# A change to a kernel

A Trainium2 kernel in raw Bass. Each change is traced through the code before it is run; then its result is given, and at the end why.

## The inputs

From the reference program:

~~~python
D_MODEL = 1024
BATCH = 1
SEQ = 512
DEPTH = 1
HEAD_DIM = 64
D_ATTN = D_MODEL // 2
D_RWKV = D_MODEL - D_ATTN
N_Q_HEADS = D_ATTN // HEAD_DIM
N_KV_HEADS = max(1, N_Q_HEADS // 4)
Q_PER_KV = N_Q_HEADS // N_KV_HEADS
D_KV = N_KV_HEADS * HEAD_DIM
WINDOW = 128
BLOCK = 128
N_BUCKETS = 32
MAX_DISTANCE = 128
N_RWKV_HEADS = D_RWKV // HEAD_DIM
LORA_DECAY = 64
LORA_ICLR = 64
LORA_GATE = 128
RWKV_COLS = 3 * D_RWKV + LORA_DECAY + LORA_ICLR + LORA_GATE
RWKV_SPLITS = (D_RWKV, 2 * D_RWKV, 3 * D_RWKV, 3 * D_RWKV + LORA_DECAY, 3 * D_RWKV + LORA_DECAY + LORA_ICLR)
D_IN = D_ATTN + 2 * D_KV + RWKV_COLS
D_FF = 4 * D_MODEL
CONV_WIDTH = 3
NORM_EPS = 1e-6
GN_EPS = 64e-5
NEG_INF = -1e30
DEPTH_2 = 2
ROT_DIM = HEAD_DIM // 4
ROPE_THETA = 500000.0
Q_BLOCK = 128
EPS = 1e-6
FOX_HEADS = D_MODEL // (2 * HEAD_DIM)
FOX_WIDTH = FOX_HEADS * HEAD_DIM
FOX_FGATE_BIAS = 3.0
DIFF_V_DIM = 2 * HEAD_DIM
DIFF_HEADS = D_MODEL // (2 * DIFF_V_DIM)
DSA_NOPE = HEAD_DIM - ROT_DIM
def setup_inputs(seed=0):
    out = dict(first_inputs(seed))
    for name, value in second_inputs(seed + 1).items():
        if name != "x":
            out[name + "_2"] = value
    return out
def setup_inputs(seed=0):
    import zlib
    import numpy as np
    out = dict(_drawn_inputs(seed))
    spreads = {}
    factors = {'norm_mix_post': 2.691,
     'norm_ffn_pre': 2.943,
     'norm_ffn_post': 3.988,
     'sinks': 4.297,
     'ln_x_g': 3.039,
     'attn_norm_2': 3.798,
     'ffn_norm_2': 4.288,
     'final_norm_2': 2.848,
     'ev_fgate_b_2': 5.496,
     'ev_lambda_q1_2': 3.653,
     'ev_lambda_k1_2': 2.684,
     'ev_subln_2': 7.25,
     'od_kv_norm_2': 8.0,
     'ffn_conv_b_2': 4.213}
    for name, (base, spread) in spreads.items():
        noise = np.random.default_rng([zlib.crc32(name.encode()), seed]).standard_normal(out[name].shape)
        drawn = base * np.exp(spread * noise) if base else spread * noise
        out[name] = __import__('jax').numpy.asarray(drawn.astype(out[name].dtype))
    for name, factor in factors.items():
        out[name] = (out[name] * factor).astype(out[name].dtype)
    return out
~~~

## The kernel

This version passes the check below. Parts that the changes do not touch are left out, as marked.

~~~python
from contextlib import ExitStack, contextmanager
import math
import numpy as np
import concourse.bass as bass
from concourse import mybir
ALU = mybir.AluOpType
ACT = mybir.ActivationFunctionType
AX = mybir.AxisListType
F32 = mybir.dt.float32
F32R = mybir.dt.float32r
P = 128
D = 1024
KD = D // P
S = 512
NT = S // P
HD = 64
NH = 8
# ... lines 18 to 85 left out
class Signal:
    def __init__(self, handle):
        self.h, self.n = handle, 0
    def by(self, ins):
        ins.then_inc(self.h, 1)
        self.n += 1
        return ins
class Chain:
    def __init__(self, eng, signal, turn=None):
        self.eng, self.s, self.turn = eng, signal, turn
    def __call__(self, ins):
        self.s.by(ins)
        self.eng.wait_ge(self.s.h, self.s.n if self.turn is None else self.turn + self.s.n)
# ... lines 99 to 102 left out
def _program(nc, a, out, whole):
    names = [0]
    def sb(ctx, name, shape, dt=F32, side=None):
        names[0] += 1
        tile = ctx.enter_context(nc.sbuf_tensor(f"{name}_{names[0]}", shape, dt, side=side))
        rest = -(-4 * math.prod(shape[1:]) // 32) * 32 % 128
        if rest:
            names[0] += 1
            ctx.enter_context(nc.sbuf_tensor(f"pad_{names[0]}", [P, (128 - rest) // 4], F32, side=side))
        return tile
    here, stale, clear = [], [], []
    def sig(name, kept=False):
        names[0] += 1
        h = clear.pop() if clear and not kept else whole.enter_context(nc.semaphore(f"{name}_{names[0]}"))
        if not kept:
            here.append(h)
        return Signal(h)
    @contextmanager
    def stage(params=None):
# ... lines 122 to 125 left out
            def _(pool):
                for h in old:
                    pool.sem_clear(h)
                if params:
                    params(pool)
# ... lines 131 to 134 left out
    bank = [banks[:, i, :] for i in range(8)]
    scratch = nc.dram_tensor("scratch", (NH, RLEN), F32, kind="Internal").ap()
    forgets = nc.dram_tensor("forgets", (NH, S), F32, kind="Internal").ap()
    whole.enter_context(nc.sbuf_tensor("first_pad", [P, 24], F32))
    xT = sb(whole, "xT", [P, KD, S])
    cst = sb(whole, "cst", [P, 3 * P])
    ident, ones, pair = (cst[:, i * P:(i + 1) * P] for i in range(3))
# ... lines 142 to 147 left out
    def open_feed():
        feed["scope"] = ExitStack()
        feed["hi"], feed["lo"] = (sb(feed["scope"], n, [P, KD, S], F32R, "right") for n in ("xhi", "xlo"))
        feed["acc"], feed["rs"] = (sb(feed["scope"], n, [P, S], F32, "right")[:, :] for n in ("acc", "rs"))
# ... lines 152 to 171 left out
    RAW, CUT, AHEAD = 2, 4, 2
    LOADED = RAW + AHEAD
# ... lines 174 to 177 left out
    w_hi, w_lo, w_used = (sig(n, True) for n in ("w_hi", "w_lo", "w_used"))
    def rows(w, r0, nr, c0, nc_=P):
        return w[r0:r0 + nr * P, bass.ds(c0, nc_)].rearrange("(k p) n -> p k n", p=P)
    def tile_of(w, c0, r0=0, nr=KD):
        return lambda slot: [(slot[:, 0:nr, :], rows(w, r0, nr, c0))]
# ... lines 183 to 187 left out
    wd, wod = a["od_w_in_2"][0], a["od_w_out_2"][0]
# ... lines 189 to 193 left out
    in_ev = [tile_of(we, c0) for c0 in [1544, 2056] + [2568 + 128 * m for m in range(4)] + [o + 128 * m for m in range(1, 4) for o in (1544, 2056)]
             + [1536] + [1024 + 128 * m for m in range(4)] + [o + 128 * m for m in range(4) for o in (0, 512)]]
    in_od = [tile_of(wd, 656 + 128 * m) for m in range(2)] + [twice(wd, 916), tile_of(wd, 912)] \
        + [tile_of(wd, 128 * m) for m in range(4)] + [twice(wd, 640), tile_of(wd, 512)] \
        + [tile_of(wd, 980 + 128 * m) for m in range(12)]
    def up_slots(w, ff, first, pairs):
        return [tile_of(w, o + 128 * (first + m)) for m in range(pairs) for o in (0, ff)]
    def down_slots(w, first, parts):
        return [tile_of(w, 128 * m, 128 * (first + k), n) for m in range(KD) for k, n in parts]
    PARTS1 = [(0, 8), (8, 8)]
    PARTS2 = [(0, 6), (6, 6), (12, 5), (17, 5)]
    plan = list(in1) + [tile_of(wo1, 128 * m) for m in range(8)]
    for ch in range(2):
        plan += up_slots(wu1, FF1, 16 * ch, 16) + down_slots(wd1, 16 * ch, PARTS1)
# ... lines 208 to 214 stand in the diff
        if s >= len(plan):
            return
        if s >= RAW:
            sp.wait_ge(w_lo.h, s - RAW + 1)
        for dst, src in plan[s](raw[s % RAW]):
            sp.dma_start(dst, src).then_inc(loaded[s % RAW].h, 16)
# ... lines 221 to 224 left out
    height = [plan[s_](raw[s_ % RAW])[0][0].shape[1] for s_ in range(len(plan))]
    def split_hi(act, s):
        if s >= len(plan):
            return
        act.wait_ge(loaded[s % RAW].h, arrived[s])
        if s >= CUT:
            act.wait_ge(w_used.h, s - CUT + 1)
        n = height[s]
        w_hi.by(act.activation(whi[s % CUT][:, 0:n, :], raw[s % RAW][:, 0:n, :], ACT.Copy))
    def lower(pool, b, c, n):
        return pool.tensor_tensor(wlo[c][:, 0:n, :], raw[b][:, 0:n, :], whi[c][:, 0:n, :].bitcast(F32), ALU.subtract)
    def split_lo(pool, s):
        if s >= len(plan):
            return
        pool.wait_ge(w_hi.h, s + 1)
        w_lo.by(lower(pool, s % RAW, s % CUT, height[s]))
    def three_passes(pe, acc, b, n, hi, lo, first, last, ready=None):
        for k in range(n):
            if ready:
                pe.wait_ge(ready.h, k + 1)
            pe.matmul(acc, whi[b][:, k, :], hi(k), start=first and k == 0, stop=False)
            pe.matmul(acc, whi[b][:, k, :], lo(k), start=False, stop=False)
            mm = pe.matmul(acc, wlo[b][:, k, :], hi(k), start=False, stop=last and k == n - 1)
        return mm
    act_chain, dve_chain = sig("act_chain", True), sig("dve_chain", True)
    def cst_dma(sp, dst, name, signal, rows_=P):
# ... lines 251 to 286 left out
    def setup():
        with ExitStack() as ctx:
            xin = sb(ctx, "xin", [P, NT, D])
            prow = sb(ctx, "prow", [P, P])
            sq = sb(ctx, "sq", [P, 2, S])
            hi, lo, acc = feed["hi"], feed["lo"], feed["acc"]
            s_x, s_p, turned, taken, packed = sig("s_x"), sig("s_p", True), sig("turned"), sig("taken"), sig("packed")
            squared, summed, uppered = sig("squared"), sig("summed"), sig("uppered")
# ... lines 295 to 301 left out
            def _(sp):
                sp.dma_start(cst[:, :], a["cst"][:, 0:3 * P]).then_inc(s_x.h, 16)
                sp.dma_start(xin[:, :, :], a["x"][0].rearrange("(t p) d -> p t d", p=P)).then_inc(s_x.h, 16)
                for s in range(LOADED):
                    load(sp, s)
            @block.tensor
            def _(pe):
                pe.wait_ge(s_p.h, 16 * len(rows_of))
                pe.wait_ge(s_x.h, 32)
                pe.transpose(bank[7][:, 0:NROW], prow[0:NROW, :], ident[0:NROW, 0:NROW]).then_inc(packed.h, 1)
                for k in range(KD):
# ... lines 313 to 316 left out
                    mm.then_inc(turned.h, 1)
            @block.vector
            def _(dve):
                dve.wait_ge(packed.h, 1)
                dve.tensor_copy(pcol[:, :], bank[7][:, 0:NROW]).then_inc(taken.h, 1)
                for k in range(KD + 1):
                    if k < KD:
                        dve.wait_ge(turned.h, k + 1)
                        dve.tensor_copy(xT[:, k, :], bank[k][:, :]).then_inc(taken.h, 1)
                    if k >= 1:
                        dve.wait_ge(taken.h, k + 1)
                        dve.wait_ge(uppered.h, k)
                        dve.scalar_tensor_tensor(lo[:, k - 1, :], xT[:, k - 1, :], col("norm_mix_pre", k - 1), hi[:, k - 1, :].bitcast(F32),
                                                 ALU.mult, ALU.subtract)
                    if k >= 2:
                        dve.wait_ge(squared.h, k)
                        if k >= 3:
                            dve.wait_ge(summed.h, k - 2)
                        dve.tensor_tensor(acc, acc, sq[:, (k - 1) % 2, :], ALU.add).then_inc(summed.h, 1)
            @block.scalar
            def _(act):
                for k in range(KD):
                    act.wait_ge(taken.h, k + 2)
                    act.activation(hi[:, k, :], xT[:, k, :], ACT.Identity, scale=col("norm_mix_pre", k)).then_inc(uppered.h, 1)
                    if k >= 3:
                        act.wait_ge(summed.h, k - 2)
                    act.activation(sq[:, k % 2, :] if k else acc, xT[:, k, :], ACT.Square).then_inc(squared.h, 1)
                for s in range(AHEAD):
                    split_hi(act, s)
    class Rstd:
# ... lines 347 to 351 left out
        def sums(self, pe, q, tile):
            for t in range(NT):
                x = t * self.n + q
                mm = pe.matmul(bank[self.base][:, x:x + 1], tile[:, t * P:(t + 1) * P], ones[:, 0:1], start=True, stop=True)
            return mm
# ... lines 357 to 367 left out
        def dve(self, dve):
            dve.wait_ge(self.ready.h, 1)
# ... lines 370 to 375 left out
    def norm(src, n, width, eps, finish, groups=1):
        with ExitStack() as ctx:
            sq = sb(ctx, "sq", [P, n, S])
            squared, added = sig("squared"), sig("added")
# ... lines 380 to 383 left out
            def _(act):
                for k in range(n):
                    squared.by(act.activation(sq[:, k, :], src(k), ACT.Square))
                rs.act(act)
            @block.tensor
            def _(pe):
                for q in range(groups):
                    if per > 1:
                        pe.wait_ge(added.h, (q + 1) * (per - 1))
                    else:
                        pe.wait_ge(squared.h, q + 1)
                    mm = rs.sums(pe, q, sq[:, q * per, :])
                rs.ready.by(mm)
                rs.pe(pe)
# ... lines 398 to 502 left out
        def __init__(self, ctx, cosT, sinT, banks_=(4, 5, 6)):
# ... lines 504 to 538 left out
    def project(n, dst, lead=None, side=None, post=None, before=None):
        s0 = state["s"]
# ... lines 541 to 546 left out
        with ExitStack() as ctx:
            def pool_part(pool):
# ... lines 549 to 560 left out
            def _(sp):
                side.sp(sp)
                for m in range(n):
                    load(sp, s0 + LOADED + m)
# ... lines 565 to 618 left out
    def project_out(oT, scale, mixed=None, make_side=None, nk=KD, halves=None):
        s0, n = state["s"], KD
        free, moved, uppered, squared, summed = (sig(x) for x in ("free", "moved", "uppered", "squared", "summed"))
        with ExitStack() as ctx:
            hi, lo = halves or (sb(ctx, "hi", [P, nk, S], F32R), sb(ctx, "lo", [P, nk, S], F32R))
            sq, acc = sb(ctx, "sq", [P, 2, S]), feed["acc"]
            lead = None if halves else Cut(oT, hi, lo, nk)
            side = make_side(ctx) if make_side else None
            def pool_part(pool):
                for m in range(n):
                    split_lo(pool, s0 + m + AHEAD)
            block = ctx.enter_context(stage(pool_part))
            @block.sync
            def _(sp):
                if side:
                    side.sp(sp)
                for m in range(n):
                    load(sp, s0 + LOADED + m)
# ... lines 637 to 687 left out
    def ffn(w_up, ff, w_down, conv, first, pairs, parts, func, add, acc_to, make_lead=None, tail=None):
# ... lines 689 to 901 left out
        def __init__(self, ctx, rows_, turned, widest, turned_width=None):
# ... lines 903 to 907 left out
        def __init__(self, ctx, units, s_banks, t_banks, o_banks, sink=None, lam=None, buffers=4, share=None):
# ... lines 909 to 977 left out
                    ins = dve.tensor_tensor_reduce(self.ex[u % self.NE][:, g, 0:w], bank[banks_[g]][:, 0:w], x["bias"][g], -HD ** -0.5,
                                                    3e38 if self.sink is None else x["nsink"][g], ALU.add, ALU.min, self.f(u, "neg", g))
# ... lines 980 to 1040 left out
            def _(pe):
                for i in range(at.U + 4):
                    at.pe(pe, i)
            @block.vector
            def _(dve):
                for i in range(at.U + 5):
                    at.dve(dve, i)
            @block.scalar
            def _(act):
                for i in range(at.U + 4):
                    at.act(act, i)
# ... lines 1052 to 1056 left out
            def _(pe):
                for n, (_, srcs) in enumerate(pairs):
                    if n >= 8:
                        pe.wait_ge(taken.h, n - 7)
                    for q, src in enumerate(srcs):
                        mm = pe.transpose(bank[n % 8][:, q * P:(q + 1) * P], src, ident)
                    mm.then_inc(flipped.h, 1)
            @block.vector
            def _(dve):
                for n, (dst, srcs) in enumerate(pairs):
                    dve.wait_ge(flipped.h, n + 1)
                    dve.tensor_copy(dst, bank[n % 8][:, 0:len(srcs) * P].rearrange("p (q c) -> p q c", q=len(srcs))).then_inc(taken.h, 1)
# ... lines 1069 to 1326 left out
                def _(sp):
                    sp.dma_start(wgu, a["w_gate_up"][0]).then_inc(got.h, 16)
# ... lines 1329 to 1349 left out
                def _(act):
                    for m in range(4):
                        act.wait_ge(gd.h, m + 1)
                        act.activation(sqd[:, m, :], dd[:, m, :], ACT.Square).then_inc(g1.h, 1)
                    act.wait_ge(g3.h, 1)
                    act.activation(st[:, 1, :], st[:, 0, :], ACT.Sqrt).then_inc(rooted.h, 1)
# ... lines 1356 to 1410 left out
        N, s0 = len(in1), state["s"]
# ... lines 1412 to 1425 left out
        tanhed, lifted, gates, scanned, squared, summed, bounded, rooted, inverted, spread, normed, bonus_in, bonus_sum, bonus, exped = (
            sig(x) for x in ("tanhed", "lifted", "gates", "scanned", "squared", "summed", "bounded", "rooted", "inverted", "spread",
                             "normed", "bonus_in", "bonus_sum", "bonus", "exped"))
        lead = Ready(ctx)
        block = ctx.enter_context(stage())
# ... lines 1431 to 1624 left out
    def even_mixer(oT, f):
        lam_init = 0.8 - 0.6 * math.exp(-0.3 * 0)
        N, OUT, s0 = len(in_ev), KD, state["s"]
        ROT, BV, AF, AV = [0, 1, 6, 7, 8, 9, 10, 11], 2, 12, 13
        DIFF, FOX, VB_TURN, VA_TURN, NORM = 8, 20, 7, 18, 18
        with ExitStack() as ctx:
            vta, vtb = (sb(ctx, n, [P, NT, 4, P]) for n in ("vta", "vtb"))
            ident_r, mask_r = (sb(ctx, n, [P, P], F32R)[:, :] for n in ("ident_r", "mask_r"))
# ... lines 1633 to 1640 left out
            hi2, lo2, hi1, lo1 = (sb(ctx, n, [P, 4, S], F32R) for n in ("hi2", "lo2", "hi1", "lo1"))
            of_a = [vta[:, t, :, :].rearrange("p m n -> p (m n)") for t in range(NT)]
            of_b = [vtb[:, t, :, :].rearrange("p m n -> p (m n)") for t in range(NT)]
            rt, crs, srs, sq = of_a[0:2], of_a[2], of_a[3], of_b
# ... lines 1645 to 1650 left out
            for h in range(4):
                for n in range(NT):
                    x = (n + 1) * P
                    first_units.append(dict(maps=[(bq[p0:p0 + HD, h, n * P:x], bk[p0:p0 + HD, h, 0:x]) for p0 in (0, HD)], w=x, mask=None,
                                            bias=[mask[:, S - x:S]] * 2, values=[[vtb[:, b, h, :]] for b in range(n + 1)], dst=ob[:, h, n * P:x]))
# ... lines 1656 to 1661 left out
            free, got, summed, exped, made, did, spreading, stored, vb_turned, vb_taken, va_turned, va_taken = (
                sig(n) for n in ("free", "got", "summed", "exped", "made", "did", "spreading", "stored", "vb_turned", "vb_taken", "va_turned", "va_taken"))
            copied, swapped, used, turned, squared, totalled, meaned, rooted, inverted, spread, finished, uppered, ready, added, risen = (
# ... lines 1665 to 1674 left out
            def pool_part(pool):
# ... lines 1676 to 1704 left out
            def _(pe):
# ... lines 1706 to 1741 left out
                def turn(t, src, b, signal):
                    for q in range(4):
                        mm = pe.transpose(bank[b][:, q * P:(q + 1) * P], src[:, q, t * P:(t + 1) * P], ident)
                    mm.then_inc(signal.h, 1)
# ... lines 1746 to 1874 left out
            def _(dve):
# ... lines 1876 to 1900 left out
                def lower2(k):
                    dve.wait_ge(risen.h, k + 1)
                    dve.tensor_tensor(lo2[:, k, :], oT[:, k, :], hi2[:, k, :].bitcast(F32), ALU.subtract)
# ... lines 1904 to 1910 left out
                for m in range(N):
# ... lines 1912 to 1942 left out
                    if m in (FOX + 1, FOX + 2):
                        for k in (2 * (m - FOX - 1), 2 * (m - FOX - 1) + 1):
                            dve.wait_ge(uppered.h, k + 1)
                            dve.tensor_tensor(lo1[:, k, :], ob[:, k, :], hi1[:, k, :].bitcast(F32), ALU.subtract).then_inc(ready.h, 1)
                for i in range(2 * (N - FOX), LAST):
# ... lines 1948 to 1951 left out
                    if 1 <= j <= OUT:
                        dve.wait_ge(w_used.h, s0 + N + j)
                        dve.tensor_tensor(xT[:, j - 1, :], bank_of(N + j - 1), xT[:, j - 1, :], ALU.add).then_inc(added.h, 1)
# ... lines 1955 to 1973 left out
    class Indexer(Side):
# ... lines 1975 to 1980 left out
            self.score, self.work = (sb(ctx, n, [P, NT - 1, S]) for n in ("score", "work"))
            self.part = sb(ctx, "part", [P, 3, S])
            self.top, self.cnt = sb(ctx, "top", [P, NT - 1, 8]), sb(ctx, "cnt", [P, NT - 1])
            self.iwt = sb(ctx, "iwt", [P, NT, 4])
            self.sq = sb(ctx, "sq", [P, S])
# ... lines 1986 to 1995 left out
        def first_pe(self, pe):
            for t in range(NT):
                mm = pe.transpose(bank[7][:, t * P:(t + 1) * P], self.ciw[:, t * P:(t + 1) * P], ident)
            mm.then_inc(self.turned.h, 1)
            for x, (n, h) in enumerate(self.order):
                if x >= 3:
                    pe.wait_ge(self.clipped.h, x - 2)
                p0 = h % 2 * HD
                pe.matmul(bank[4 + x % 3][:, 0:(n + 1) * P], self.iq[p0:p0 + HD, h // 2, n * P:(n + 1) * P], self.ik[p0:p0 + HD, 0:(n + 1) * P],
                          start=True, stop=True).then_inc(self.logit.h, 1)
        def first_act(self, act):
            for x, (n, h) in enumerate(self.order):
                act.wait_ge(self.logit.h, x + 1)
                if x >= 3:
                    act.wait_ge(self.added.h, x - 2)
                act.activation(self.part[:, x % 3, 0:(n + 1) * P], bank[4 + x % 3][:, 0:(n + 1) * P], ACT.Relu).then_inc(self.clipped.h, 1)
        def pe(self, pe, free, m):
# ... lines 2013 to 2017 left out
            if m == self.ckv_at + 2:
                pe.wait_ge(self.squared.h, 1)
                pe.matmul(bank[7][:, :], ones, self.sq[:, :], start=True, stop=True).then_inc(self.summed.h, 1)
        def act(self, act, m):
            if m == self.ckv_at + 2:
                act.wait_ge(self.scaled.h, self.ckv_at + 1)
                act.activation(self.sq[:, :], self.ckv, ACT.Square).then_inc(self.squared.h, 1)
            if m == 14:
                act.wait_ge(self.meaned.h, 1)
                act.activation(self.sq[:, :], self.part[:, 0, :], ACT.Sqrt).then_inc(self.rooted.h, 1)
        def dve(self, dve, chain, free):
            dve.memset(self.ukp[:, :, 0:ROT], 0.0)
            dve.wait_ge(self.turned.h, 1)
            chain(dve.tensor_scalar(self.iwt[:, :, :], bank[7][:, :].rearrange("p (t n) -> p t n", t=NT)[:, :, 0:4], 0.5, None, ALU.mult))
            tiles_ = [(n, slice(0, (n + 1) * P)) for n in range(1, NT)]
            for x, (n, h) in enumerate(self.order):
                w = (n + 1) * P
                sc, part = self.score[:, n - 1, 0:w], self.part[:, x % 3, 0:w]
# ... lines 2036 to 2038 left out
                else:
                    dve.wait_ge(self.added.h, x)
                    self.added.by(dve.scalar_tensor_tensor(sc, part, self.iwt[:, n, h:h + 1], sc, ALU.mult, ALU.add))
            dve.wait_ge(self.got.h, 80)
            dve.wait_ge(self.added.h, len(self.order))
            for n, _ in tiles_:
                x = self.score[:, n - 1, n * P:(n + 1) * P]
                ins = dve.tensor_tensor(x, x, self.future, ALU.add)
            chain(ins)
            rotations = {3: 0, 5: 1, 7: 2, 9: 3, 10: self.kr_at}
            for i in range(self.ROUNDS):
                for n, w in tiles_:
                    if i:
                        dve.wait_ge(self.struck.h, 3 * (i - 1) + n)
                    dve.max(self.top[:, n - 1, :], (self.work if i else self.score)[:, n - 1, w]).then_inc(self.found.h, 1)
# ... lines 2054 to 2059 left out
                if i == self.ROUNDS - 5:
                    dve.wait_ge(self.summed.h, 1)
                    dve.tensor_scalar(self.part[:, 0, :], bank[7][:, :], 1.0 / P, EPS, ALU.mult, ALU.add).then_inc(self.meaned.h, 1)
            dve.wait_ge(self.found.h, 3 * self.ROUNDS)
            def each(op):
                for n, w in tiles_:
                    ins = op(self.score[:, n - 1, w], self.work[:, n - 1, w], self.keep[:, n - 1, w], self.top[:, n - 1, 7:8],
                             self.cnt[:, n - 1:n])
                chain(ins)
# ... lines 2069 to 2071 left out
            each(lambda sc, wk, kp, thr, cnt: dve.tensor_scalar(sc, sc, thr, None, ALU.is_equal))
            each(lambda sc, wk, kp, thr, cnt: dve.tensor_tensor_scan(wk, sc, sc, 0.0, ALU.add, ALU.max))
            each(lambda sc, wk, kp, thr, cnt: dve.scalar_tensor_tensor(wk, wk, cnt, sc, ALU.is_le, ALU.mult))
            each(lambda sc, wk, kp, thr, cnt: dve.tensor_tensor(kp, kp, wk, ALU.add))
            each(lambda sc, wk, kp, thr, cnt: dve.tensor_scalar(kp, kp, -1.0, 1e30, ALU.add, ALU.mult))
            dve.wait_ge(self.rooted.h, 1)
            chain(dve.reciprocal(self.part[:, 1, :], self.sq[:, :]))
# ... lines 2079 to 2085 stand in the diff
                ckv, kr = sb(ds, "ckv", [P, 1, S]), sb(ds, "kr", [P, 1, S])
                ukp = sb(ds, "ukp", [P, NH, HD])
                wuv = sb(ds, "wuv", [P, NH, HD])
                future = sb(ds, "future", [P, P])
                keep = sb(ds, "keep", [P, NT - 1, S])
                with ExitStack() as pr:
                    iq, ik, ciw = sb(pr, "iq", [P, 2, S]), sb(pr, "ik", [P, S]), sb(pr, "ciw", [P, S])
                    with ExitStack() as c1:
# ... lines 2094 to 2096 left out
                    dsts = [cq[:, m, :] for m in range(4)] + [kr[:, 0, :], ckv[:, 0, :]] + [t[:, m, :] for t in (sq_, sk_, sv_) for m in range(4)]
# ... lines 2098 to 2102 left out
                with ExitStack() as c1:
# ... lines 2104 to 2106 left out
                    def _(pe):
                        for m in range(4):
                            pe.matmul(bank[m][:, :], ukp[:, 2 * m:2 * m + 2, :].rearrange("p h n -> p (h n)"), ckv[:, 0, :],
                                      start=True, stop=True).then_inc(made.h, 1)
                        for t in range(NT):
                            pe.matmul(bank[4 + t][:, :], ckv[:, 0, t * P:(t + 1) * P], wuv[:, :, :].rearrange("p h n -> p (h n)"),
                                      start=True, stop=True).then_inc(made.h, 1)
                    @block.vector
                    def _(dve):
                        for m in range(4):
                            dve.wait_ge(made.h, m + 1)
                            dve.tensor_copy(dk[:, m, :], bank[m][:, :]).then_inc(keyed.h, 1)
                        dve.wait_ge(keyed.h, 4)
                        for p0 in (0, HD):
                            dve.tensor_copy(dk[p0:p0 + ROT, :, :], kr[p0:p0 + ROT, 0:1, :].broadcast_to([ROT, 4, S]))
                    @block.scalar
                    def _(act):
                        for t in range(NT):
                            act.wait_ge(made.h, 4 + t + 1)
                            act.activation(dv[:, t, :, :].rearrange("p m n -> p (m n)"), bank[4 + t][:, :], ACT.Copy)
                units = []
                for m in range(NH // 2):
                    for n in range(NT):
                        w = (n + 1) * P
                        units.append(dict(maps=[(cq[p0:p0 + HD, m, n * P:w], dk[p0:p0 + HD, m, 0:w]) for p0 in (0, HD)], w=w, mask=None,
                                          bias=[future[:, :] if n == 0 else keep[:, n - 1, 0:w]] * 2,
# ... lines 2133 to 2238 stand in the diff
            turned, stored = sig("turned"), sig("stored")
            copied = [sig("copied_act"), sig("copied_dve")]
            rs_ = Rstd(ctx, 1, D, EPS, 7)
            block = ctx.enter_context(stage())
            @block.tensor
            def _(pe):
                rs_.ready.by(rs_.sums(pe, 0, feed["acc"]))
                for n in range(2 * NT):
# ... lines 2247 to 2249 left out
                    for m in range(4):
                        mm = pe.transpose(bank[n][:, m * P:(m + 1) * P], xT[:, 4 * q + m, t * P:(t + 1) * P], ident)
                    mm.then_inc(turned.h, 1)
            @block.scalar
            def _(act):
                rs_.act(act)
                act.wait_ge(rs_.inverted.h, 1)
                for n in range(0, 2 * NT, 2):
                    act.wait_ge(turned.h, n + 1)
                    act.activation(res[:, n // NT, n % NT, :], bank[n][:, :], ACT.Identity, scale=rs_.st[:, 2, n % NT:n % NT + 1]).then_inc(copied[0].h, 1)
            @block.vector
            def _(dve):
                rs_.dve(dve)
                dve.wait_ge(rs_.inverted.h, 1)
                for n in range(1, 2 * NT, 2):
                    dve.wait_ge(turned.h, n + 1)
                    dve.tensor_scalar(res[:, n // NT, n % NT, :], bank[n][:, :], rs_.st[:, 2, n % NT:n % NT + 1], None, ALU.mult)\
                       .then_inc(copied[1].h, 1)
            @block.sync
            def _(sp):
                for n in range(2 * NT):
                    q, t = n // NT, n % NT
                    sp.wait_ge(copied[n % 2].h, n // 2 + 1)
                    sp.dma_start(out[0][t * P:(t + 1) * P, q * 4 * P:(q + 1) * 4 * P], res[:, q, t, :]).then_inc(stored.h, 16)
                sp.wait_ge(stored.h, 16 * 2 * NT)
# ... lines 2275 to 2277 left out
    def layer_one():
        with ExitStack() as rw:
# ... lines 2280 to 2284 left out
            with ExitStack() as at:
                qT, kvv, bias = sb(at, "qT", [P, 4, S]), sb(at, "kvv", [P, 4, S]), sb(at, "bias", [P, NH, 2 * P])
# ... lines 2287 to 2293 left out
        open_feed()
        project_out(f, None, f, OutSide)
        return f
    def layers():
        f = layer_one()
        for ch in range(2):
            ffn(wu1, FF1, wd1, conv1, 16 * ch, 16, PARTS1, ACT.Gelu_apprx_tanh, ch == 1, f,
                (lambda ctx, y: Post(ctx, f, "norm_mix_post", ("norm_ffn_pre", 0), y[0:2])) if ch == 0 else None,
                ("sums",) if ch == 1 else None)
        for layer in range(2):
            with ExitStack() as at:
                oT = sb(at, "oT", [P, KD, S])
                if layer == 0:
# ... lines 2307 to 2314 stand in the diff
    final()
    close_feed()
_OUTS = [((1, S, D), "float32")]
def kernel(**inputs):
    import numpy as _np
    import concourse.bacc as _bacc
# ... lines 2321 to 2323 left out
    arrays, args = {}, {}
    inputs["cst"] = constants()
    for name, value in inputs.items():
        v = _np.ascontiguousarray(value)
        arrays[f"in_{name}_dram"] = v
        args[name] = nc.dram_tensor(f"in_{name}_dram", v.shape, _mybir.dt.from_np(v.dtype), kind="ExternalInput").ap()
# ... lines 2330 to 2333 left out
~~~

## The check

Each version is built for the chip and then run in the instruction-level simulator with its race detector on. The run must end, and the outputs must be finite and agree with the reference within bounds. A version can fail by a data race, a semaphore race, a deadlock, NaN or inf, wrong values, a read of memory that it has not written, or a refusal by the build. The simulator fills memory that was never written with NaN and refuses most reads of bytes that still belong to an earlier tile.

## Change 1, to the kernel above

~~~diff
--- before.py
+++ after.py
@@ -208,7 +208,7 @@
     for layer in range(2):
         plan += (in_ev, in_od)[layer]
         plan += ([tile_of(woe, 128 * m, 512, 4) for m in range(8)] + [tile_of(woe, 128 * m, 0, 4) for m in range(8)] if layer == 0
-                 else [tile_of(wod, 128 * m) for m in range(8)])
+                 else [tile_of(wod, 128 * m, 0, 4) for m in range(8)] + [tile_of(wod, 128 * m, 512, 4) for m in range(8)])
         plan += up_slots(wu2[layer], FF2, 0, 22) + down_slots(wd2[layer], 0, PARTS2)
     state = {"s": 0}
     def load(sp, s):
@@ -2079,7 +2079,10 @@
             chain(dve.scalar_tensor_tensor(self.ckv, self.ckv, col("kv_norm"), self.part[:, 1, :], ALU.mult, ALU.mult))
     def odd_mixer(cosT, sinT, oT):
         with ExitStack() as ctx:
-            sq_, sk_, sv_ = (sb(ctx, n, [P, 4, S]) for n in ("sq", "sk", "sv"))
+            with ExitStack() as shape:
+                sq_, sk_ = (sb(shape, n, [P, 4, S]) for n in ("sq", "sk"))
+            hi2, lo2 = (sb(ctx, n, [P, 4, S], F32R) for n in ("hi2", "lo2"))
+            sv_ = sb(ctx, "sv", [P, 4, S])
             past, after = sb(ctx, "past", [P, P]), sb(ctx, "after", [P, P])
             with ExitStack() as ds:
                 cq = sb(ds, "cq", [P, 4, S])
@@ -2133,106 +2136,235 @@
                                           values=[[dv[:, b, m, p0:p0 + HD] for p0 in (0, HD)] for b in range(n + 1)],
                                           dst=oT[:, m, n * P:w]))
                 attend(units)
-            stick_breaking(sq_, sk_, sv_, past, after, oT)
-    def stick_breaking(q, k, v, past, after, oT):
+            stick_breaking(sq_, sk_, sv_, past[:, :], after[:, :], oT, hi2, lo2)
+            open_feed()
+            project_out(None, ("ffn_norm", KD), nk=4, halves=(hi2, lo2))
+    def stick_breaking(q, k, v, past, after, oT, hi2, lo2):
+        PAIRS, OUT, s0 = NH // 2, KD, state["s"]
         W = [S - b * P for b in range(NT)]
-        at_b = [sum(W[:b]) for b in range(NT)]
+        CHUNKS = [[(0, 0)], [(1, 0), (3, 3 * P)], [(2, 0)]]
+        LEN = [sum(W[b] for b, _ in c) for c in CHUNKS]
+        FROM = [sum(LEN[:r]) for r in range(3)]
+        at_b = {b: FROM[r] + c0 for r, c in enumerate(CHUNKS) for b, c0 in c}
         ALL = sum(W)
+        PARTS = {0: (0, 1, 2), 1: (3,), 2: (4,), 3: (5,), 4: (6,), 5: (7,)}
+        SPLITS = {-1: (2, 3), 0: (4, 5), 1: (6,), 2: (7,), 3: (8,), 4: (9,), 5: ()}
+        STEPS = range(-1, PAIRS + 2)
         with ExitStack() as ctx:
             vt = sb(ctx, "vt", [P, NT, 4, P])
-            turn([(vt[:, t, :, :], [v[:, m, t * P:(t + 1) * P] for m in range(4)]) for t in range(NT)])
-            zs = [sb(ctx, f"zs{i}", [P, ALL]) for i in range(3)]
-            sp_ = [sb(ctx, f"sp{i}", [P, ALL]) for i in range(2)]
-            aw = [sb(ctx, f"aw{i}", [P, ALL]) for i in range(2)]
-            zed, logs, masked, summed, args_, exped, cut, weighed, otk = (
-                sig(n) for n in ("zed", "logs", "masked", "summed", "args", "exped", "cut", "weighed", "otk"))
-            zcopied = sig("zcopied")
-            block = ctx.enter_context(stage())
+            zs = [sb(ctx, f"zs{i}", [P, 2, ALL]) for i in range(4)]
+            sp_ = [sb(ctx, f"sp{i}", [P, 2, ALL]) for i in range(2)]
+            two, three = sb(ctx, "two", [P, 2, 2 * P]), sb(ctx, "three", [P, 2, 3 * P])
+            hi1, lo1 = sb(ctx, "hi1", [P, 4, S], F32R), sb(ctx, "lo1", [P, 4, S], F32R)
+            ident_r, mask_r = (sb(ctx, n, [P, P], F32R)[:, :] for n in ("ident_r", "mask_r"))
+            (zed, zcopied, folded, absed, logs, softened, tails, summed, subbed, exped, weighed, otk, turned, vt_taken, masking, uppered, ready, added, risen) = (
+                sig(n) for n in ("zed", "zcopied", "folded", "absed", "logs", "softened", "tails", "summed", "subbed", "exped", "weighed", "otk",
+                                 "turned", "vt_taken", "masking", "uppered", "ready", "added", "risen"))
+            def pool_part(pool):
+                def tail(u, g):
+                    s = sp_[u % 2]
+                    pool.wait_ge(softened.h, 2 * u + g + 1)
+                    if u >= 1:
+                        pool.wait_ge(summed.h, 6 * (u - 1) + 3 * g + 3)
+                    pool.tensor_copy(two[:, g, 0:P], s[:, g, at_b[2]:at_b[2] + P]).then_inc(tails.h, 1)
+                    pool.tensor_tensor(two[:, g, P:2 * P], s[:, g, at_b[2] + P:at_b[2] + 2 * P], s[:, g, at_b[3]:at_b[3] + P], ALU.add).then_inc(tails.h, 1)
+                    pool.tensor_copy(three[:, g, 0:P], s[:, g, at_b[1]:at_b[1] + P]).then_inc(tails.h, 1)
+                    pool.wait_ge(tails.h, 8 * u + 4 * g + 2)
+                    pool.tensor_tensor(three[:, g, P:3 * P], s[:, g, at_b[1] + P:at_b[1] + 3 * P], two[:, g, :], ALU.add).then_inc(tails.h, 1)
+                for i in STEPS:
+                    if 0 <= i < PAIRS:
+                        tail(i, 0)
+                        tail(i, 1)
+                    for j in SPLITS[i]:
+                        split_lo(pool, s0 + j)
+            block = ctx.enter_context(stage(pool_part))
+            @block.sync
+            def _(sp):
+                for j in range(OUT):
+                    load(sp, s0 + LOADED + j)
             @block.tensor
             def _(pe):
-                for i in range(NH + 2):
-                    if i < NH:
-                        p0 = i % 2 * HD
-                        for b in range(NT):
-                            if i >= 1:
-                                pe.wait_ge(zcopied.h, (i - 1) * NT + b + 1)
-                            pe.matmul(bank[b][:, 0:W[b]], k[p0:p0 + HD, i // 2, b * P:(b + 1) * P], q[p0:p0 + HD, i // 2, b * P:S],
-                                      start=True, stop=True).then_inc(zed.h, 1)
-                    u = i - 1
-                    if 0 <= u < NH:
-                        pe.wait_ge(masked.h, u + 1)
-                        for b in range(NT):
-                            x = u * NT + b
-                            if x >= 3:
-                                pe.wait_ge(args_.h, x - 2)
-                            o = bank[4 + x % 3]
-                            mm = pe.matmul(o[:, 0:W[b]], after[:, :], sp_[u % 2][:, at_b[b]:at_b[b] + W[b]], start=True, stop=b == NT - 1)
-                            for c in range(b + 1, NT):
-                                mm = pe.matmul(o[:, (c - b) * P:W[b]], ones, sp_[u % 2][:, at_b[c]:at_b[c] + W[c]], start=False, stop=c == NT - 1)
+                def score(m, r):
+                    n = 3 * m + r
+                    if n >= 2:
+                        pe.wait_ge(zcopied.h, 2 * (n - 1))
+                    base = 2 * (n % 2)
+                    for b, c0 in CHUNKS[r]:
+                        for x0 in range((W[b] - 1) // (2 * P) * 2 * P, -1, -2 * P):
+                            x1 = min(x0 + 2 * P, W[b])
+                            for g, p0 in enumerate((0, HD)):
+                                pe.matmul(bank[base + g][:, c0 + x0:c0 + x1], k[p0:p0 + HD, m, b * P:(b + 1) * P],
+                                          q[p0:p0 + HD, m, b * P + x0:b * P + x1], start=True, stop=False, skip_group_check=True)
+                        for g in range(2):
+                            mm = pe.matmul(bank[base + g][:, c0:c0 + P], ident_r, mask_r, start=False, stop=True, skip_group_check=True)
+                    mm.then_inc(zed.h, 1)
+                def sums(u):
+                    s = sp_[u % 2]
+                    for g in range(2):
+                        pe.wait_ge(softened.h, 2 * u + g + 1)
+                        for r in range(3):
+                            n = 6 * u + 3 * g + r
+                            if n >= 2:
+                                pe.wait_ge(subbed.h, n - 1)
+                            o = bank[4 + n % 2]
+                            for b, c0 in CHUNKS[r]:
+                                past_it = {0: three[:, g, :], 1: two[:, g, :], 2: s[:, g, at_b[3]:at_b[3] + P]}
+                                mm = pe.matmul(o[:, c0:c0 + W[b]], after, s[:, g, at_b[b]:at_b[b] + W[b]], start=True, stop=b == NT - 1,
+                                               skip_group_check=True)
+                                if b < NT - 1:
+                                    pe.wait_ge(tails.h, 8 * u + 4 * g + 4)
+                                    mm = pe.matmul(o[:, c0 + P:c0 + W[b]], ones, past_it[b], start=False, stop=True, skip_group_check=True)
                             mm.then_inc(summed.h, 1)
-                    u = i - 2
-                    if 0 <= u < NH:
-                        p0 = u % 2 * HD
-                        pe.wait_ge(cut.h, u + 1)
-                        if u >= 1:
-                            pe.wait_ge(otk.h, u)
-                        for b in range(NT):
-                            mm = pe.matmul(bank[7][p0:p0 + HD, b * P:S], vt[:, b, u // 2, p0:p0 + HD], aw[u % 2][:, at_b[b]:at_b[b] + W[b]],
-                                           start=b == 0, stop=b == NT - 1)
-                        mm.then_inc(weighed.h, 1)
+                def weigh(u):
+                    if u >= 1:
+                        pe.wait_ge(otk.h, u)
+                    pe.wait_ge(vt_taken.h, NT)
+                    pe.wait_ge(exped.h, 2 * u + 2)
+                    for b in range(NT):
+                        for g, p0 in enumerate((0, HD)):
+                            mm = pe.matmul(bank[6][p0:p0 + HD, b * P:S], vt[:, b, u, p0:p0 + HD], zs[u % 4][:, g, at_b[b]:at_b[b] + W[b]],
+                                           start=b == 0, stop=b == NT - 1, skip_group_check=True)
+                    mm.then_inc(weighed.h, 1)
+                def part(j):
+                    pe.wait_ge(w_lo.h, s0 + j + 1)
+                    pe.wait_ge(ready.h, 4)
+                    if j:
+                        pe.wait_ge(added.h, j)
+                    three_passes(pe, bank[7][:, :], (s0 + j) % CUT, 4, lambda x: hi1[:, x, :], lambda x: lo1[:, x, :], True, True).then_inc(w_used.h, 1)
+                pe.wait_ge(masking.h, 2)
+                for i in STEPS:
+                    parts = list(PARTS.get(i, ()))
+                    if i + 1 < PAIRS:
+                        score(i + 1, 0)
+                        score(i + 1, 1)
+                    if i == -1:
+                        for t in range(NT):
+                            if t >= 2:
+                                pe.wait_ge(vt_taken.h, t - 1)
+                            for m in range(4):
+                                mm = pe.transpose(bank[4 + t % 2][:, m * P:(m + 1) * P], v[:, m, t * P:(t + 1) * P], ident)
+                            mm.then_inc(turned.h, 1)
+                    if i == 0:
+                        part(parts.pop(0))
+                        part(parts.pop(0))
+                    if 0 <= i - 1 < PAIRS:
+                        if i == 1:
+                            pe.wait_ge(vt_taken.h, NT)
+                        sums(i - 1)
+                    if i + 1 < PAIRS:
+                        score(i + 1, 2)
+                    if i == PAIRS + 1:
+                        part(parts.pop(0))
+                    if 0 <= i - 2 < PAIRS:
+                        weigh(i - 2)
+                    for j in parts:
+                        part(j)
             @block.scalar
             def _(act):
-                chain = Chain(act, act_chain)
                 act.preload_act_table_set("natural_log_exp_and_others")
-                for i in range(NH + 2):
-                    if i < NH:
-                        if i >= 3:
-                            act.wait_ge(args_.h, (i - 2) * NT)
-                        if i >= 2:
-                            act.wait_ge(summed.h, (i - 1) * NT)
-                        for b in range(NT):
-                            act.wait_ge(zed.h, i * NT + b + 1)
-                            zcopied.by(act.activation(zs[i % 3][:, at_b[b]:at_b[b] + W[b]], bank[b][:, 0:W[b]], ACT.Copy, scale=HD ** -0.5))
-                        act.wait_ge(zcopied.h, (i + 1) * NT)
-                        s = sp_[i % 2][:, :]
-                        chain(act.activation(s, zs[i % 3][:, :], ACT.Abs))
-                        chain(act.activation(s, s, ACT.Exp, scale=-1.0))
-                        logs.by(act.activation(s, s, ACT.Ln, bias=1.0))
-                    u = i - 1
-                    if 0 <= u < NH:
-                        act.wait_ge(args_.h, (u + 1) * NT)
-                        exped.by(act.activation(aw[u % 2][:, :], aw[u % 2][:, :], ACT.Exp))
+                act.activation(ident_r, ident, ACT.Copy).then_inc(masking.h, 1)
+                def copy(m, r):
+                    n = 3 * m + r
+                    act.wait_ge(zed.h, n + 1)
+                    if m >= 4:
+                        act.wait_ge(weighed.h, m - 3)
+                    for g in range(2):
+                        act.activation(zs[m % 4][:, g, FROM[r]:FROM[r] + LEN[r]], bank[2 * (n % 2) + g][:, 0:LEN[r]], ACT.Copy, scale=HD ** -0.5)\
+                            .then_inc(zcopied.h, 1)
+                def soften(u, g):
+                    s = sp_[u % 2][:, g, :]
+                    act.wait_ge((folded, absed)[g].h, u + 1)
+                    act.activation(s, s, ACT.Exp, scale=(1.0, -1.0)[g]).then_inc(logs.h, 1)
+                    act.wait_ge(logs.h, 4 * u + 2 * g + 1)
+                    act.activation(s, s, ACT.Ln, bias=1.0).then_inc(logs.h, 1)
+                def absolute(m):
+                    act.wait_ge(zcopied.h, 6 * m + 6)
+                    if m >= 2:
+                        act.wait_ge(summed.h, 6 * (m - 2) + 6)
+                    act.activation(sp_[m % 2][:, 1, :], zs[m % 4][:, 1, :], ACT.Abs).then_inc(absed.h, 1)
+                def weights(u, g):
+                    act.wait_ge(subbed.h, 6 * u + 3 * g + 3)
+                    act.activation(zs[u % 4][:, g, :], zs[u % 4][:, g, :], ACT.Exp).then_inc(exped.h, 1)
+                for i in STEPS:
+                    if 0 <= i < PAIRS:
+                        soften(i, 0)
+                        soften(i, 1)
+                    if i + 1 < PAIRS:
+                        copy(i + 1, 0)
+                        copy(i + 1, 1)
+                    if 0 <= i - 1 < PAIRS:
+                        weights(i - 1, 0)
+                    if i + 1 < PAIRS:
+                        copy(i + 1, 2)
+                    if i + 1 < PAIRS:
+                        absolute(i + 1)
+                    if 0 <= i - 1 < PAIRS:
+                        weights(i - 1, 1)
+                    if i == -1:
+                        for x in range(4):
+                            act.activation(hi1[:, x, :], oT[:, x, :], ACT.Copy).then_inc(uppered.h, 1)
                     u = i - 2
-                    if 0 <= u < NH:
-                        p0 = u % 2 * HD
+                    if 0 <= u < PAIRS:
                         act.wait_ge(weighed.h, u + 1)
-                        otk.by(act.activation(oT[p0:p0 + HD, 4 + u // 2, :], bank[7][p0:p0 + HD, :], ACT.Copy))
+                        act.activation(oT[:, 4 + u, :], bank[6][:, :], ACT.Copy).then_inc(otk.h, 1)
+                        act.wait_ge(otk.h, u + 1)
+                        act.activation(hi2[:, u, :], oT[:, 4 + u, :], ACT.Copy).then_inc(risen.h, 1)
+                    for j in SPLITS[i]:
+                        split_hi(act, s0 + j)
             @block.vector
             def _(dve):
-                chain = Chain(dve, dve_chain)
-                for i in range(NH + 1):
-                    u = i - 1
-                    if 0 <= u < NH:
-                        w = aw[u % 2]
-                        if u >= 2:
-                            dve.wait_ge(weighed.h, u - 1)
-                        for b in range(NT):
-                            dve.wait_ge(summed.h, u * NT + b + 1)
-                            x = slice(at_b[b], at_b[b] + W[b])
-                            chain(dve.tensor_tensor(w[:, x], zs[u % 3][:, x], bank[4 + (u * NT + b) % 3][:, 0:W[b]], ALU.subtract))
-                            args_.by(dve.tensor_scalar(w[:, x], w[:, x], 0.0, None, ALU.min))
-                    if i < NH:
-                        s = sp_[i % 2]
-                        dve.wait_ge(logs.h, i + 1)
-                        chain(dve.scalar_tensor_tensor(s[:, :], zs[i % 3][:, :], 0.0, s[:, :], ALU.max, ALU.add))
-                        for b in range(NT):
-                            ins = dve.tensor_tensor(s[:, at_b[b]:at_b[b] + P], s[:, at_b[b]:at_b[b] + P], past[:, :], ALU.mult)
-                        masked.by(ins)
-                    if 0 <= u < NH:
-                        dve.wait_ge(exped.h, u + 1)
-                        for b in range(NT):
-                            ins = dve.tensor_tensor(w[:, at_b[b]:at_b[b] + P], w[:, at_b[b]:at_b[b] + P], past[:, :], ALU.mult)
-                        cut.by(ins)
+                dve.tensor_scalar(mask_r, past, 1e30, -1e30, ALU.mult, ALU.add).then_inc(masking.h, 1)
+                def fold(m):
+                    dve.wait_ge(zcopied.h, 6 * m + 5)
+                    if m >= 2:
+                        dve.wait_ge(summed.h, 6 * (m - 2) + 3)
+                    z = zs[m % 4][:, 0, :]
+                    dve.scalar_tensor_tensor(sp_[m % 2][:, 0, :], z, -1.0, z, ALU.mult, ALU.min).then_inc(folded.h, 1)
+                def soften(u, g):
+                    s = sp_[u % 2][:, g, :]
+                    dve.wait_ge(logs.h, 4 * u + 2 * g + 2)
+                    dve.scalar_tensor_tensor(s, zs[u % 4][:, g, :], 0.0, s, ALU.max, ALU.add).then_inc(softened.h, 1)
+                def subtract(u, g):
+                    for r in range(3):
+                        n = 6 * u + 3 * g + r
+                        dve.wait_ge(summed.h, n + 1)
+                        if n == 6 * u + 3 * g:
+                            dve.wait_ge(softened.h, 2 * u + g + 1)
+                        x = zs[u % 4][:, g, FROM[r]:FROM[r] + LEN[r]]
+                        dve.tensor_tensor(x, x, bank[4 + n % 2][:, 0:LEN[r]], ALU.subtract).then_inc(subbed.h, 1)
+                def add(j):
+                    dve.wait_ge(w_used.h, s0 + j + 1)
+                    dve.tensor_tensor(xT[:, j, :], bank[7][:, :], xT[:, j, :], ALU.add).then_inc(added.h, 1)
+                def lower2(u):
+                    dve.wait_ge(risen.h, u + 1)
+                    dve.tensor_tensor(lo2[:, u, :], oT[:, 4 + u, :], hi2[:, u, :].bitcast(F32), ALU.subtract)
+                for i in STEPS:
+                    parts = list(PARTS.get(i, ()))
+                    if i == -1:
+                        fold(0)
+                        for t in range(NT):
+                            dve.wait_ge(turned.h, t + 1)
+                            dve.tensor_copy(vt[:, t, :, :].rearrange("p m n -> p (m n)"), bank[4 + t % 2][:, :]).then_inc(vt_taken.h, 1)
+                        for x in range(4):
+                            dve.wait_ge(uppered.h, x + 1)
+                            dve.tensor_tensor(lo1[:, x, :], oT[:, x, :], hi1[:, x, :].bitcast(F32), ALU.subtract).then_inc(ready.h, 1)
+                        continue
+                    if i == 0:
+                        add(parts.pop(0))
+                        add(parts.pop(0))
+                    for g in range(2):
+                        if 0 <= i - 1 < PAIRS:
+                            subtract(i - 1, g)
+                        if i < PAIRS:
+                            soften(i, g)
+                    if i + 1 < PAIRS:
+                        fold(i + 1)
+                    if 0 <= i - 3 < PAIRS:
+                        lower2(i - 3)
+                    for j in parts:
+                        add(j)
+                lower2(PAIRS - 1)
+            state["s"] += OUT
     def final():
         with ExitStack() as ctx:
             res = sb(ctx, "res", [P, 2, NT, 4 * P])
@@ -2307,8 +2439,6 @@
                     even_mixer(oT, f)
                 else:
                     odd_mixer(cosT, sinT, oT)
-                    open_feed()
-                    project_out(oT, ("ffn_norm", KD))
             ffn(wu2[layer], FF2, wd2[layer], conv2[layer], 0, 22, PARTS2, ACT.Silu, True, xT, lambda ctx, y: Ready(ctx),
                 ("feed", "attn_norm", KD) if layer == 0 else ("last", "final_norm"))
     layers()
~~~

### Trace

1. Diff, in order.
 - `plan`: the odd layer's output weights become eight tiles of rows 0–511, then eight of rows 512–1023, each of height 4.
 - `odd_mixer`: `sq_`, `sk_` are opened and closed in `shape`; `hi2`, `lo2` (F32R, same shape) follow, then `sv_`.
 - The call passes `hi2`, `lo2`; `open_feed` and `project_out(None, ..., nk=4, halves=...)` move inside.
 - `stick_breaking`: two heads per trip, chunks in banks 0–3, sums in banks 4/5, values in bank 6, eight output parts in bank 7. New buffers are `zs` x4, `sp_` x2, `two`, `three`, `hi1`, `lo1`, `ident_r`, `mask_r`; there are 18 signals and pool work.
 - `layers`: the old two calls go.

2. Layout. W = 512, 384, 256, 128. LEN = 512, 512, 256 and FROM = 0, 512, 1024. So `at_b` is 0:0, 1:512, 3:896, 2:1024, and ALL = 1280. Chunk 1 fills columns 0–383 and 384–511 of one bank, within 2 KiB.

3. Do the repeated `start=True` writes lose the mask sum in `score`? For W=512, x0 runs 256, 0. The last start writes 0:256 and leaves those bits set; the mask matmul then adds at 0:128. For W=384 the order is 256:384, then 0:256, mask at 0:128, and only then b=3 starts at 384 and gets its own mask. By the Trainium skill's PSUM page, start clears the bank's bits and not its data, so finished columns survive. The descending order makes this right.

4. Bank reuse in `score`: chunk n waits `zcopied >= 2*(n-1)`. At n=2 that is 2, both copies of chunk 0. At n=11 it is 20, chunks 0 to 9 copied. Banks `2*(n%2)` and +1 are free both times.

5. Sums. `two` holds s2[0:P] and s2[P:2P]+s3; `three` holds s1[0:P] and s1[P:3P]+`two`. The ones matmuls cover 384, 256 and 128 columns, equal to those operands. In chunk 1, b=1 is finished before b=3 starts. Bank `4 + n%2` waits `subbed >= n-1`; n=2 waits 1, n=23 waits 22. The first two uses follow `vt_taken >= 4`, so the transposes in banks 4/5 have been drained.

6. Pool tail: four increments per head. For u=0, g=0 the last add waits 2, and both halves of `two` are written by then. The third increment comes from the same engine after them, and its bytes are apart from those the add writes. For u=1, g=1 the wait is 8+4+2=14. Overwriting `two[:, g]` waits `summed >= 6(u-1)+3g+3`, the last read of that g. All operands are SBUF, legal for Pool.

7. `sp_` and `zs` reuse. `fold(2)` waits `summed >= 3`, `absolute(2)` waits 6, and PE's sums waited on all tails first, so Pool's reads are over too. `zs[m % 4]` never wraps with PAIRS=4. `fold(m)` waits `zcopied >= 6m+5`, which is the fifth copy, the last with g=0. `soften(u,1)` has no direct `zcopied` wait; `logs >= 4u+4` follows `absed`, which follows `zcopied >= 6m+6`. Subtract waits `softened` before writing in place; Exp waits `subbed` 3 or 6 per pair; `weigh` waits `exped >= 2u+2`.

8. Does the aliasing of `sq_`/`sk_` by `hi2`/`lo2` destroy q or k too early? Act writes `hi2[:, u, :]` at i=u+2 after `weighed >= u+1`. PE issued every score of pair u at steps u-1, before `weigh(u)`, and the skill states that matmuls complete in order. At i=2 slot 0 is overwritten; `score(3, ...)` reads slot 3. `lo2[:, u]` comes after `risen`, later still. The last slot: u=3 at i=5, after score(3). Each slot is written by its new name before `project_out` reads it, and q and k are read only under the names that wrote them. Each tile is 8192 bytes with no pad, so the slots coincide if the allocator reuses the closed space; no later tile can take the bytes while `hi2` and `lo2` live.

9. Weight stream. Splits s0+2..s0+9 follow SPLITS, and the preceding stage left two ready. `split_hi` of j=4 at i=0 needs `w_used >= s0+1`, given by part 0 in the same step. j=6 at i=1 needs part 2 (i=0); j=7 at i=2 needs part 3 (i=1); j=9 at i=4 needs part 5 (i=3). Part 2 needs split 2 (i=-1); part 7 (i=5) needs split 7 (i=2). Loads are s0+4..s0+11; load s0+4 waits `w_lo >= s0+3`, from split 2. `state["s"] += 8`, and the second eight tiles are rows 512 onward, matching `oT[:, 4+u]` in `hi2`.

10. Deadlock, step i=1: PE scores pair 2, chunks 0 and 1; sums(0) needs `softened` and `tails`, both from step 0 work. DVE subtracts as sums arrive. Its soften(1,0) needs Act's first work of the step, which needs fold(1) from step 0. Act copies (2,0) and (2,1), then weights(0,0) needs `subbed >= 3`; PE's score(2,2) comes after sums(0). No loop arises. At i=5 PE runs part 7, then `weigh(3)`; DVE's `add(7)` precedes `lower2(3)`. At i=0 DVE's `add(0)`, `add(1)` match PE's two early parts.

11. Bank 7: part j waits `added >= j` and `add(j)` waits `w_used >= s0+j+1`. Bank 6: b=0 covers all 512 columns on each half with start; `otk >= u` guards reuse. `masking` takes one increment from Act and one from DVE, and the wait is for both.

12. Values. `mask_r` is 0 where `past` is 1, else -1e30; after the 1/8 scale it is -1.25e29. min(-z, z) is -1.25e29, Exp gives 0, Ln(1) gives 0, max gives 0, and the final Exp gives 0. That replaces the multiplications by `past` with no infinity. Dropping `min 0` lets the exponent exceed 0 only by rounding, provided `after` includes its own row, whose contents are not printed.

13. Space. Printed or inferable KiB: xT 16, cst 1.5, raw 8, whi and wlo 32, oT 16, hi2/lo2/sv 24, past and after 1, vt 8, zs 40, sp 20, two and three 5, hi1/lo1 16, two masks 1, plus cos/sin about 4: near 192.5 of about 208. The lifetime of `f` and other persistent tiles are in omitted lines, so no exact total can be formed. The later `open_feed` adds 36 only after the big buffers close.

14. Does `project_out` with `halves` still touch its `None` source? `lead = None if halves` skips `Cut`; the rest is omitted.

15. Forecast: no ordering fault is met. The riskiest access is `hi2` over `sq_`, closed by `act.wait_ge(weighed.h, u + 1)`. The residual risks are space and the closed-tile use. A pass is expected.

Verdict before the run: it passes the check (chance of passing: 77 in 100).

### Result

The version deadlocked.

~~~text
DeadlockException: Deadlock detected!
simulate(): machine quiescent with 71 timeline(s) still parked — deadlock:
  core 0 I-13138: parked on SemWait { wait: SyncWait { sync_type: semaphore, id: 103, ant_name: Some("w_lo_25"), wait_mode: sem_ge_imm, wait_value: Some(267), wait_reg: None }, receive_overhead_ns: 0 }
  core 0 I-13181: parked on SemWait { wait: SyncWait { sync_type: semaphore, id: 165, ant_name: Some("copied_343"), wait_mode: sem_ge_imm, wait_value: Some(1), wait_reg: None }, receive_overhead_ns: 29 }
  core 0 I-13548: parked on SemWait { wait: SyncWait { sync_type: semaphore, id: 161, ant_name: Some("vb_turned_339"), wait_m
~~~

## Trying a fix

The message parks one instruction on `w_lo` at 267 and another on id 165 at 1; the third line is cut. `sig` recycles handles through `clear.pop()`, so `copied_343` need not be an `even_mixer` wait. It is likely `vt_taken`, and 267 likely `load(sp, s0 + 4)`. In `stick_breaking`, step -1, the change put `fold(0)` before DVE's `vt` copies. `fold(0)` waits `zcopied >= 5`, supplied by `copy(0, 2)`, which waits `zed >= 3` from `score(0, 2)`. PE issues that after four transposes, and t=2 waits `vt_taken >= 1`, which DVE gives only after `fold(0)`. Act never reaches split 2, so `w_lo` stays short. DVE must drain the transposes first; moving `fold(0)` suffices and leaves PE's bank order alone. No other printed step repeats this inversion.

~~~diff
--- before.py
+++ after.py
@@ -2342,8 +2342,8 @@
                     parts = list(PARTS.get(i, ()))
                     if i == -1:
-                        fold(0)
                         for t in range(NT):
                             dve.wait_ge(turned.h, t + 1)
                             dve.tensor_copy(vt[:, t, :, :].rearrange("p m n -> p (m n)"), bank[4 + t % 2][:, :]).then_inc(vt_taken.h, 1)
+                        fold(0)
                         for x in range(4):
                             dve.wait_ge(uppered.h, x + 1)
~~~

The `vt` copies need only transposes that no fold feeds, so PE reaches `score(0, 2)`, Act makes the fifth `zcopied`, and `fold(0)` then runs. Counts, buffers and space stay the same, and `soften(0, 0)` still waits for `folded`. Retracing steps 0 to 5 finds each wait supplied. The remaining risk is a race or value fault hidden behind this deadlock, including in the unprinted `halves` path of `project_out`. A pass is likely. Chance of passing: 85 in 100.

The patched version passed the check.

The run confirms that moving `fold(0)` cures the deadlock, with no fault behind it; the patched version was not run on a chip. It does not confirm which waits ids 103 and 165 are. "After four transposes" should read sixteen, four per `turned` increment. "DVE must drain the transposes first" is too strong: PE could issue `score(0, 2)` ahead of them. Only `fold(0)`'s place before the `vt` copies is given up.

## Why change 1 failed

The rule is that in-order queues cannot pass an unsatisfied wait, so each wait's producer has to stand ahead, in its own queue, of anything that depends on that wait. The Trainium skill's page on debugging hangs names unsatisfiable semaphore waits as a cause, so a chip would hang too (not run). Before the change, `turn([...])` filled `vt` ahead of `stick_breaking`'s `stage()`, apart from the scores.

The trace in hindsight. Step 10 went wrong. It opened with "Deadlock, step i=1", concluded "No loop arises" from that trip, and then looked only at i = 5 and 0. The first trip, i = -1, was never walked, though it alone contains the transposes and DVE's `continue` branch.

Step 4 checked the count that `score` waits for at n = 2, which is right, but not where PE issues that chunk. Step 7 correctly read `fold(m)` as waiting for the fifth copy of the pair; it remained to ask what stands ahead of that copy's chunk in PE's queue when m = 0.

Step 9 placed splits by trip number and assumed that Act reaches them. Step 15's "no ordering fault is met" rested on step 10 and is false with it. Steps 13 and 15 left space open as a risk; the patched version, with the same buffers, passed. Step 1 also miscounts: the list of signals in `stick_breaking` has nineteen names, not 18, which has no part in the deadlock.

To carry over. When a software pipeline is rewritten, write out each engine's queue for every trip that differs from the steady one, the first included, and check that every wait's producer stands ahead, in its own queue, of any wait depending on it; matching counts alone do not show this.
